# A change to a kernel

A Trainium2 kernel in Tile. Each change is traced through the code before it is run; then its result is given, and at the end why.

## The inputs

From the reference program:

~~~python
D_MODEL = 1024
BATCH = 1
SEQ = 256
DEPTH = 2
DEEPNORM_ALPHA = (2 * DEPTH) ** 0.25
DEEPNORM_BETA = (8 * DEPTH) ** -0.25
LN_EPS = 1e-5
RMS_EPS = 1e-6
NUM_BUCKETS = 32
REL_MAX_DIST = 2048
REL_HEADS = 4
GDN_HEADS = 6
GDN_DK = 128
GDN_DV = 128
GDN_CONV = 4
GDN_CHUNK = 64
GDN_QK = GDN_HEADS * GDN_DK
GDN_V = GDN_HEADS * GDN_DV
SWA_CONFIGS = ((128, 1), (512, 4), (2048, 16))
SWA_GROUPS = len(SWA_CONFIGS)
SWA_HEADS = 4
SWA_HEAD_DIM = 64
SWA_BLOCK = 128
SWA_QKV = SWA_GROUPS * SWA_HEADS * SWA_HEAD_DIM
SWA_OUT = SWA_HEADS * SWA_HEAD_DIM
DIFF_HEADS = 4
DIFF_HEAD_DIM = 64
DIFF_QK = DIFF_HEADS * 2 * DIFF_HEAD_DIM
DIFF_V = DIFF_HEADS * 2 * DIFF_HEAD_DIM
Q_BLOCK = 128
GLA_HEADS = 4
GLA_DK = 64
GLA_DV = 128
GLA_GATE_RANK = 16
GLA_GATE_TAU = 16.0
GLA_CHUNK = 64
GLA_QK = GLA_HEADS * GLA_DK
GLA_V = GLA_HEADS * GLA_DV
D_FF = 2816
FFN_CONV = 3
EVEN_SIZES = (GDN_QK, GDN_QK, GDN_V, GDN_V, GDN_HEADS, GDN_HEADS, SWA_QKV, SWA_QKV, SWA_QKV)
N_MIXERS = 2
def setup_inputs(seed=0):
    out = dict(first_inputs(seed))
    for name, value in second_inputs(seed + 1).items():
        if name != "x":
            out[name + "_2"] = value
    return out
def setup_inputs(seed=0):
    import zlib
    import numpy as np
    out = dict(_drawn_inputs(seed))
    spreads = {}
    factors = {'gdn_norm_w': 3.852,
     'diff_lambda': 3.701,
     'diff_norm_w': 2.851,
     'gla_b_gate': 3.303,
     'gla_norm_w': 3.129,
     'ffn_conv_b': 2.767,
     'ret_gn_g_2': 8.0,
     'router_b_2': 4.097}
    for name, (base, spread) in spreads.items():
        noise = np.random.default_rng([zlib.crc32(name.encode()), seed]).standard_normal(out[name].shape)
        drawn = base * np.exp(spread * noise) if base else spread * noise
        out[name] = jnp.asarray(drawn.astype(out[name].dtype))
    for name, factor in factors.items():
        out[name] = (out[name] * factor).astype(out[name].dtype)
    return out
~~~

## The kernel

This version passes the check below. Parts that the changes do not touch are left out, as marked.

~~~python
import math
from contextlib import ExitStack, contextmanager
import numpy as np
import concourse.bass as bass
import concourse.tile as tile
from concourse import mybir
F32 = mybir.dt.float32
F32R = mybir.dt.float32r
I32 = mybir.dt.int32
U8 = mybir.dt.uint8
AF = mybir.ActivationFunctionType
ALU = mybir.AluOpType
# ... lines 13 to 15 left out
P = 128
S = 256
NT = S // P
D = 1024
KD = D // P
# ... lines 21 to 27 left out
SWA_H = 4
GRP = 3
RET_H = 8
N_EXP = 16
# ... lines 32 to 34 left out
def _consts():
# ... lines 36 to 67 left out
    off, cols, pos = {}, [], 0
# ... lines 69 to 81 left out
    ln = 255 - np.arange(384)
# ... lines 83 to 90 left out
    def __init__(self, gen, slot, ready=None, done=None):
        self.gen, self.slot, self.ready, self.done = gen, slot, ready, done
class Net:
    AHEAD_L = 5
    AHEAD_S = 2
    def __init__(self, ctx, tc, T, log=None):
# ... lines 97 to 105 left out
        self.wp = e(tc.tile_pool(name="wp", bufs=6))
# ... lines 107 to 110 left out
        self.wq = self.lnlast = None
        self.n = 0
        self.flip = 0
# ... lines 114 to 120 left out
        nc.gpsimd.affine_select(
            self.ident, self.ident, pattern=[[-1, P]], compare_op=ALU.not_equal,
            fill=1.0, base=0, channel_multiplier=1,
# ... lines 124 to 150 left out
    def drive(self, filler=None, chains=(), per=1):
        pend, active = list(chains), []
        alive = filler is not None
        def fill(n):
# ... lines 155 to 205 left out
    def bank(self):
        return self.pmm.tile([P, 512], F32, tag="mm", name=self.nm("ps"))
# ... lines 208 to 234 left out
    def cols(self, pool, src, n, m, tag):
        nc = self.nc
        ps = self.bank()
# ... lines 238 to 246 left out
    def wload(self, src, shape, ring="w"):
        i = self.li
        self.li += 1
        if self.rec:
            self.loads.append((src.tensor.name, src.offset, [list(a) for a in src.ap], shape, ring))
        if self.rec:
            self._loads_to(i)
        elif self.wq is None:
            self._loads_to(i + self.AHEAD_L)
        return i
    def _loads_to(self, i):
        while self.lnext <= min(i, len(self.loads) - 1):
            name, off, ap, shape, ring = self.loads[self.lnext]
            if ring == "wq" and self.wq is None:
                break
            n = int(np.prod(shape[1:]))
            pool = self.wp if ring == "w" else self.wq
            t = pool.tile([P, 2048], F32, tag="w", name=self.nm("w"))
            v = t[:, :n]
            if len(shape) == 3:
                v = v.rearrange("p (a b) -> p a b", a=shape[1])
            self.nc.sync.dma_start(v, bass.AP(tensor=self.byname[name], offset=off, ap=ap))
            self.ltile[self.lnext] = v
            self.lnext += 1
    def wtile(self, i):
        return self.ltile[i]
# ... lines 273 to 279 left out
    def _splits_to(self, last, j):
        if not self.rec:
            last = min(last, next(e for e in self.ends if e > j) - 1)
# ... lines 283 to 305 left out
        mm = self.nc.tensor.matmul
        mm(ps, lh, rh, start=first, stop=False)
        mm(ps, lh, rl, start=False, stop=False)
        mm(ps, ll, rh, start=False, stop=last)
# ... lines 310 to 313 left out
    def build_xT(self, xn, cols=None, fill=None):
# ... lines 315 to 339 left out
    def affine(self, out, in_, cols, k, on_act):
        a, b = cols[0][:, k : k + 1], cols[1][:, k : k + 1]
        if on_act:
            self.nc.scalar.activation(out, in_, AF.Identity, scale=a, bias=b)
        else:
            self.nc.vector.tensor_scalar(out, in_, a, b, op0=ALU.mult, op1=ALU.add)
    def projT(self, piece, cut, x, post):
        xh, xl = x
        ps = self.bank()[:, :S]
        wh, wl = self.wsplit(piece, cut)
        ps = ps[: wh.shape[2]]
# ... lines 351 to 386 left out
    def outproj(self, wd, ys, acc, n):
        last = []
# ... lines 389 to 414 left out
    def outproj_ln(self, wd, ys, x, gate=None):
        with self.tc.tile_pool(name=self.nm("op"), bufs=1) as op, self.psum_phase(acc=4, x=1) as self.pc:
            if gate is not None:
                gate = self.ada_gate(op, gate)
            acc = self.newacc()
            self.drive(self.outproj(wd, ys, acc, len(ys)))
            self.ln(op.tile([P, NT, D], F32, name=self.nm("lnt")), x, acc, gate)
# ... lines 422 to 428 left out
        ps = self.bank()
# ... lines 430 to 433 left out
        tt = self.nc.vector.tensor_tensor
# ... lines 435 to 453 left out
    def ln(self, tmp, x, acc, gate=None):
        nc = self.nc
        mvs, rss = [], []
        for t in range(NT):
            r = tmp[:, t, :]
            st = self.sm.tile([P, 2, 6], F32, tag="lnst", name=self.nm("lnst"))
            mv = self.sm.tile([P, 2], F32, tag="lnmv", name=self.nm("lnmv"))
            rs = self.sm.tile([P, 2], F32, tag="lnrs", name=self.nm("lnrs"))
            for h in range(2):
                sl = slice(h * 512, h * 512 + 512)
                a = acc[t][h]
                if gate is not None:
                    nc.vector.tensor_tensor(r[:, sl], a, gate[:, sl], op=ALU.mult)
                    a = r[:, sl]
                nc.vector.scalar_tensor_tensor(r[:, sl], x[:, t, sl], ALPHA, a, op0=ALU.mult, op1=ALU.add)
                nc.vector.bn_stats(st[:, h, :], r[:, sl])
            nc.vector.bn_aggr(mv, st)
            nc.gpsimd.tensor_scalar(rs[:, 0:1], mv[:, 1:2], LN_EPS, None, op0=ALU.add)
            self.rsqrt(rs[:, 0:1], rs[:, 0:1], 1)
            nc.gpsimd.tensor_scalar(rs[:, 1:2], mv[:, 0:1], rs[:, 0:1], -1.0, op0=ALU.mult, op1=ALU.mult)
            mvs.append(mv)
            rss.append(rs)
        for t in range(NT):
            r, mv, rs = tmp[:, t, :], mvs[t], rss[t]
            a = nc.scalar.activation(x[:, t, :512], r[:, :512], AF.Identity, scale=rs[:, 0:1], bias=rs[:, 1:2])
            b = nc.vector.tensor_scalar(x[:, t, 512:], r[:, 512:], mv[:, 0:1], rs[:, 0:1],
                                        op0=ALU.subtract, op1=ALU.mult)
        self.lnlast = (a.ins, b.ins)
# ... lines 482 to 491 left out
    def silu2(self, out, y, tmp):
        self.nc.scalar.activation(tmp, y, AF.Tanh, scale=0.5)
        self.nc.vector.scalar_tensor_tensor(out, tmp, 1.0, y, op0=ALU.add, op1=ALU.mult)
    def ffn(self, layer, xn, x):
# ... lines 496 to 499 left out
        with self.tc.tile_pool(name=self.nm("ffn"), bufs=2) as fp, self.psum_phase(acc=4, x=1) as self.pc:
            acc = self.newacc()
# ... lines 502 to 504 left out
            cw = fp.tile([P, 4, n2], F32, name="ffcw", bufs=1)
# ... lines 506 to 523 left out
            def work():
                pend = []
                for f in range(NFF):
                    if f % 2 == 0:
                        ws = [self.wload(wup[:, :, s, f * P : f * P + 2 * P], [P, KD, 2 * P]) for s in range(2)]
                        wd = self.wload(wdn[:, f : f + 2, :], [P, 2, D])
# ... lines 530 to 538 left out
    def rel_tiles(self, pool):
# ... lines 540 to 542 left out
        oh, line = tmp[:32, :384], tmp[:SWA_H, 384:]
# ... lines 544 to 549 left out
        nc.gpsimd.affine_select(anti, anti, pattern=[[1, P]], compare_op=ALU.not_equal,
                                fill=1.0, base=-(P - 1), channel_multiplier=1)
        yield
        ps = self.bank()
# ... lines 554 to 557 left out
        base = dl[:, :]
# ... lines 559 to 585 left out
    def even_mixer(self, x, n_ada=0):
# ... lines 587 to 591 left out
        with tc.tile_pool(name="em", bufs=2) as gp, self.psum_phase(c0=2, c1=2, x=1) as self.pc:
# ... lines 593 to 633 left out
            def swa_qk(i, b0):
                tl = (qb, kb)[i]
                w = self.wload(win[:, :, o_qb + i * 768 + b0 * P : o_qb + i * 768 + b0 * P + 2 * P],
                               [P, KD, 2 * P])
# ... lines 638 to 641 left out
            def swa_v(g):
                w = self.wload(win[:, :, o_qb + 1536 + g * 256 : o_qb + 1536 + g * 256 + 256], [P, KD, 256])
# ... lines 644 to 648 left out
            def swa_unit(h, t, last):
# ... lines 650 to 659 left out
                for g in range(GRP):
                    blk, po = (g * SWA_H + h) // 2, (h % 2) * 64
# ... lines 662 to 665 left out
                    nc.tensor.matmul(ps[:, o : o + nk], qb[po : po + 64, blk, t * P : t * P + P],
                                     kb[po : po + 64, blk, :nk], start=True, stop=True)
# ... lines 668 to 670 left out
                    elif t == 1 and g == 1:
# ... lines 672 to 675 left out
                    elif t == 1 and g == 2:
# ... lines 677 to 683 left out
                po = self.cb("x")
                for j in range(nb):
                    g, kt = j // (t + 1), j % (t + 1)
                    nc.tensor.matmul(po[:, :64], pT[:, j, :], vb[:, kt, g, h * 64 : h * 64 + 64],
                                     start=j == 0, stop=j == nb - 1)
                nc.vector.tensor_scalar(on_b[:, t, h * 64 : h * 64 + 64], po[:, :64], r, None, op0=ALU.mult)
                yield
                if last:
# ... lines 692 to 723 left out
            for h in range(H):
                chains.append(Chain(lambda h=h: self.gdn_head(gp, h, s3, gs), f"c{h % 2}",
                                    lambda h=h: ("qkv", h) in fl, ("gdn", h)))
            for h in range(SWA_H):
                for t in range(NT):
                    chains.append(Chain(lambda h=h, t=t: swa_unit(h, t, h == SWA_H - 1 and t == 1), "x",
                                        lambda: "swa" in fl))
            for hp in range(0, H, 2):
                chains.append(Chain(lambda hp=hp: pair_end(hp), "f",
# ... lines 733 to 738 left out
    def gdn_scalars(self, mp, o_b, gs):
# ... lines 740 to 743 left out
        w = self.wload(gs["win"][:, :, o_b : o_b + 2 * H], [P, KD, 2 * H])
        z = mp.tile([P, NT, 2 * H], F32, name="gz", bufs=1)
        ab = mp.tile([P, 2 * H], F32, name="alb", bufs=1)
        for i, n in enumerate(("gdn_a_log", "gdn_dt_bias")):
            r = self.lp.tile([P, D], F32, tag="row", bufs=1, name=self.nm("alr"))
# ... lines 749 to 756 left out
        gs["cw"] = self.cols(mp, [(0, 4, T["gdn_conv_w"][0].rearrange("j (b c) -> b j c", c=P))], 18, 4, "gcw")
# ... lines 758 to 763 left out
        nc.scalar.activation(u, u, AF.Exp, scale=-1.0)
        nc.scalar.activation(u, u, AF.Ln, bias=1.0)
        nc.vector.scalar_tensor_tensor(u, z, 0.0, u, op0=ALU.max, op1=ALU.add)
        nc.scalar.activation(beta, u[:, :, :H], AF.Exp, scale=-1.0)
# ... lines 768 to 771 left out
        ps = self.bank()
# ... lines 773 to 789 left out
    def gdn_head(self, gp, h, s3, gs):
        nc = self.nc
        tt, stt, ts = nc.vector.tensor_tensor, nc.vector.scalar_tensor_tensor, nc.vector.tensor_scalar
        mm = nc.tensor.matmul
        c = gs["c"]
        self.flags.add(("go", h))
        bank = lambda: self.cb(f"c{h % 2}")
        if h % 2 == 0:
            gs["on", h] = (gp.tile([P, NT, 2 * P], F32, tag="gon", name=self.nm("gon")),
                           self.sm.tile([P, NT, 2], F32, tag="goss", name=self.nm("goss")))
        on, ss = gs["on", h - h % 2]
        pqk = bank()
        pv = bank()
# ... lines 803 to 817 left out
        for t in range(NT):
            ts(kq[:, 2 * t, :], pqk[:, (2 + t) * P : (3 + t) * P], rn[:, 2 + t : 3 + t], None, op0=ALU.mult)
            ts(kq[:, 2 * t + 1, :], pqk[:, t * P : t * P + P], rn[:, t : t + 1], float(P) ** -0.5,
# ... lines 821 to 824 left out
        pT = bank()
# ... lines 826 to 831 left out
        for t in range(NT):
            ts(vb[:, t, :], pv[:, t * P : t * P + P], gs["hb"][:, t, h : h + 1], None, op0=ALU.mult)
        yield
        pT2 = bank()
        for t in range(NT):
            mm(pT2[:, (1 + t) * P : (2 + t) * P], gs["g"][:, t, h : h + 1].to_broadcast([P, P]), c["U"],
# ... lines 838 to 845 left out
        nc.scalar.activation(dd[:, 0], dd[:, 0], AF.Exp, scale=-1.0)
# ... lines 847 to 849 left out
        pk = bank()
# ... lines 851 to 861 left out
        ps = bank()
# ... lines 863 to 867 left out
        nc.gpsimd.tensor_copy(dt.rearrange("p t a b -> p (t a) b"),
                              self.ident[:, None, :].to_broadcast([P, 2 * NT, P]))
        mask = lambda lv: mk[:, lv : lv + 1, :].to_broadcast([P, NT, 2 * P])
        nc.vector.copy_predicated(df, mask(0), na.rearrange("p t a b -> p t (a b)"))
        yield
        for lv in range(1, 7):
            ps = bank()
# ... lines 875 to 879 left out
            ps = bank()
# ... lines 881 to 890 left out
        pd = bank()
# ... lines 892 to 896 left out
        pe = bank()
# ... lines 898 to 900 left out
        pd = bank()
# ... lines 902 to 904 left out
        pe = bank()
        mm(pe[:, :P], dt[:, 1, 1, :], vb[:, 1, :], start=True, stop=True)
        self.copy(dl[:, 1, :], pe[:, :P])
        po = bank()
        mm(po[:, :P], qk[:, 0, :], dl[:, 0, :], start=True, stop=True)
        yield
        jk = gp.tile([P, P], F32, tag="gjk", name=self.nm("gjk"), bufs=1)
        mm(po[:, P : 2 * P], kqT[:, 4, :], st, start=True, stop=False)
        mm(po[:, P : 2 * P], qk[:, 1, :], dl[:, 1, :], start=False, stop=True)
        for t in range(NT):
            src = po[:, t * P : t * P + P]
# ... lines 916 to 918 left out
    def rms_gate(self, pool, on, ss, nw, n, gate, ys):
# ... lines 920 to 925 left out
        for t in range(NT):
# ... lines 927 to 930 left out
            if gate is not None:
                nc.gpsimd.tensor_tensor(on[:, t, :], on[:, t, :], gate[:, t, :], op=ALU.mult)
# ... lines 933 to 935 left out
    def odd_mixer(self, x, xn, n_ada=0):
# ... lines 937 to 939 left out
        tt, stt = nc.vector.tensor_tensor, nc.vector.scalar_tensor_tensor
        mm = nc.tensor.matmul
        act = nc.scalar.activation
        with tc.tile_pool(name="om", bufs=2) as op, self.psum_phase(d0=1, d1=1, g=3) as self.pc:
            one = lambda shape, nm, dt=F32: op.tile(shape, dt, name=nm, bufs=1)
# ... lines 945 to 948 left out
            self.ln_fix(oo.rearrange("p a t c -> p a (t c)"), xn, 0, 0, 1)
# ... lines 950 to 983 left out
            def gate_proj():
                w = self.wload(win[:, :, 3072:3088], [P, KD, 16])
# ... lines 986 to 989 left out
            def pT(off, dst, scale, flag, b0=0):
                for b in (b0,):
                    w = self.wload(win[:, :, off + b * P : off + b * P + 256], [P, KD, 256])
                    for j in range(2):
                        def post(ps, b=b, j=j):
# ... lines 995 to 997 left out
                            elif scale == 1.0:
                                self.copy(dst[:, b + j, :], ps)
                            else:
                                act(dst[:, b + j, :], ps, AF.Copy, scale=scale)
                            if b + j == dst.shape[1] - 1:
                                fl.add(flag)
                        yield from self.projT(w, lambda v, j=j: v[:, :, j * P : j * P + P], x, post)
            def pN(off, dst, flag, post1, b0):
                for b in (b0,):
                    w = self.wload(win[:, :, off + b * 256 : off + b * 256 + 256], [P, KD, 256])
# ... lines 1008 to 1016 left out
            def gla():
# ... lines 1018 to 1025 left out
                act(uf, uf, AF.Exp, scale=-1.0)
# ... lines 1027 to 1044 left out
                def decay(lv):
# ... lines 1046 to 1049 left out
                    tt(o, v, v[:, :, 0:1, s - 1 : s].to_broadcast([P, 4 * (64 >> lv), 2, s]), op=ALU.subtract)
                    act(dl, dl, AF.Abs)
                    act(dl, dl, AF.Exp, scale=-1.0)
# ... lines 1053 to 1059 left out
                for lv in range(6, -2, -1):
# ... lines 1061 to 1063 left out
                    elif lv == 0:
# ... lines 1065 to 1068 left out
                    for n in range(4):
                        for e in range(2):
                            po = e * 64
                            mm(pa[e][:, n * P : n * P + P], ke[po : po + 64, n, :], qe[po : po + 64, n, :],
                               start=True, stop=True)
                    for e in range(2):
                        nc.vector.copy_predicated(aT[:, e], m[:, None, :].to_broadcast([P, 4, P]),
# ... lines 1076 to 1081 left out
                for b in range(2):
                    act(ke[:, b, :], bv[:, b, 0, :], AF.Exp, scale=-1.0, bias=bv[:, b, 0, P - 1 : P])
# ... lines 1084 to 1094 left out
                for h in range(4):
                    po = (h % 2) * 64
                    mm(ps[po : po + 64, (h // 2) * P : (h // 2) * P + P], kn[:, h // 2, po : po + 64],
# ... lines 1098 to 1119 left out
            def diff_unit(h, t):
# ... lines 1121 to 1127 left out
                stt(sc, ps[:, : 2 * nk].rearrange("p (j k) -> p j k", j=2), 0.125,
                    self.rel[:, h : h + 1, 256 - nk :].to_broadcast([P, 2, nk]), op0=ALU.mult, op1=ALU.add)
# ... lines 1130 to 1153 left out
            def r_post(d, ps):
                self.silu2(d, ps, d)
# ... lines 1156 to 1169 left out
            for h in range(4):
                for t in range(NT):
                    chains.append(Chain(lambda h=h, t=t: diff_unit(h, t), f"d{t}",
                                        lambda: {"dfq", "dfk", "dfv"} <= fl, ("df", h, t)))
            chains.append(Chain(lambda: self.rms_gate(op, onc, ssc, dnw, 4, None, ysc), "f",
# ... lines 1175 to 1177 left out
    def ada_init(self):
        nc, T = self.nc, self.T
        cc = self.cols(self.const, [(0, 1, T["c_2"].rearrange("o (b j c) -> (o b) j c", c=P, j=1))],
                       KD, 1, "adacc").rearrange("p m n -> p (m n)")
        th = self.sm.tile([P, KD], F32, tag="adath", name="adath", bufs=1)
        self.silu2(th, cc, th)
        nc.vector.tensor_scalar(cc, th, 0.5, None, op0=ALU.mult)
        ab = T["ada_b_2"].rearrange("i j (b m c) -> (i j b) m c", c=P, m=1)
        self.adac = self.cols(self.const, [(0, 1, ab)], 96, 1, "adac").rearrange("p m (i b) -> p (m i) b", b=24)
# ... lines 1187 to 1190 left out
    def ada(self, n):
# ... lines 1192 to 1199 left out
        for _ in range(min(n, len(self.adaq))):
            i, c = self.adaq.pop(0)
            w = self.T["ada_w_2"][i // 2, i % 2].rearrange("(k p) c -> p k c", p=P)
            wi = self.wload(w[:, :, c * 256 : c * 256 + 256], [P, KD, 256])
            wt = self.wtile(wi)
            ps = self.bank()
            for k in range(KD):
                q = (k % 4) * 32
                nc.tensor.matmul(ps[q : q + 32, :256], self.adas[:, k : k + 1].to_broadcast([P, 32]),
                                 wt[:, k, :], start=k < 4, stop=k >= 4, tile_position=(0, q))
# ... lines 1210 to 1219 left out
    def ada_gate(self, pool, i):
        g = pool.tile([P, D], F32, tag="adag", bufs=1, name=self.nm("adag"))
        return self.ada_gate_to(g, i)
    def ada_gate_to(self, g, i):
        for a in range(2):
            ps = self.bank()
            for b in range(4):
                self.nc.tensor.matmul(ps[:, b * P : b * P + P],
                                      self.adac[:, i, 16 + 4 * a + b : 17 + 4 * a + b].to_broadcast([P, P]),
                                      self.ident, start=True, stop=True)
            self.copy(g[:, a * 512 : a * 512 + 512], ps)
        return g
    def sb_attention(self, x, xn):
# ... lines 1233 to 1235 left out
        mm, act = nc.tensor.matmul, nc.scalar.activation
        tt, stt = nc.vector.tensor_tensor, nc.vector.scalar_tensor_tensor
        ys = [None] * 8
        with tc.tile_pool(name="sb", bufs=2) as sp, self.psum_phase(z0=2, z1=2, o=1) as self.pc:
            one = lambda shape, nm: sp.tile(shape, F32, name=nm, bufs=1)
            c = self.cload(sp, "TriN", "negones")
            self.ln_fix(one([P, NT, D], "sbfix"), xn, 0, 1, 1)
            msk = one([P, 384], "sbm")
            nc.vector.memset(msk, 0.0)
            for o in (0, 256):
                nc.gpsimd.affine_select(msk[:, o : o + P], msk[:, o : o + P], pattern=[[1, P]],
                                        compare_op=ALU.is_gt, fill=-BIG, base=0, channel_multiplier=-1)
            self.lnset()
            qT, kT, v = one([P, 8, S], "sbq"), one([P, 8, S], "sbk"), one([P, NT, D], "sbv")
            def qk(i, b0):
                dst = (qT, kT)[i]
                w = self.wload(win[:, :, i * D + b0 * P : i * D + b0 * P + 256], [P, KD, 256])
                for b in (b0, b0 + 1):
                    def post(ps, b=b):
                        if i == 0:
                            act(dst[:, b, :], ps, AF.Copy, scale=0.125)
# ... lines 1257 to 1260 left out
            def vp(j):
                w = self.wload(win[:, :, 2 * D + j * 256 : 2 * D + j * 256 + 256], [P, KD, 256])
# ... lines 1263 to 1267 left out
            def pair(b):
# ... lines 1269 to 1275 left out
                for e in range(2):
# ... lines 1277 to 1280 left out
                    act(u, u, AF.Exp, scale=-1.0)
                    act(u, u, AF.Ln, bias=1.0)
                    stt(u, zm, 0.0, u, op0=ALU.max, op1=ALU.add)
                    sps.append(u)
                    zms.append(zm)
# ... lines 1286 to 1295 left out
                po = self.cb("o")
                for a in range(3):
                    for e in range(2):
                        h = 2 * b + e
                        kt, q = ((0, 0), (0, 1), (1, 1))[a]
                        mm(po[e * 64 : e * 64 + 64, q * P : q * P + P], v[:, kt, h * 64 : h * 64 + 64],
                           sps[e][:, (kt + q) * P : (kt + q + 1) * P], start=a < 2, stop=a != 1)
                y = ys[b] = self.newyT()
                self.hilo(y[0], y[1], po[:, :S])
# ... lines 1305 to 1312 left out
    def rot_tables(self, pool):
        nc, T = self.nc, self.T
        ts, stt, act = nc.vector.tensor_scalar, nc.vector.scalar_tensor_tensor, nc.scalar.activation
# ... lines 1316 to 1324 left out
        ts(ang, ang, fr, None, op0=ALU.mult)
        def reduce(out, a, mul, add, unit):
            ts(k, a, mul, add, op0=ALU.mult, op1=ALU.add)
            ts(k, k, M, None, op0=ALU.add)
            ts(k, k, -M, unit, op0=ALU.add, op1=ALU.mult)
# ... lines 1330 to 1334 left out
        for nmt, sh in (("rotc", 0.25), ("rots", 0.0)):
            o = new(nmt)
            reduce(o, ang, 1.0 / TP, sh, 1.0)
            if sh:
                ts(o, o, 0.5 * math.pi, None, op0=ALU.add)
            ts(o, o, 3.1415925, -3.1415925, op0=ALU.min, op1=ALU.max)
            res.append(o)
# ... lines 1342 to 1346 left out
    def retention(self, x, xn):
# ... lines 1348 to 1350 left out
        mm, tt, ts = nc.tensor.matmul, nc.vector.tensor_tensor, nc.vector.tensor_scalar
        ys = [None] * 16
        with tc.tile_pool(name="rt", bufs=2) as rp, self.psum_phase(r=2, o=3) as self.pc:
            self.drive(self.rot_tables(rp))
            cs, sn = self.rot
            self.ln_fix(rp.tile([P, NT, D], F32, name="rtfix", bufs=1), xn, 1, 0, 1)
            dec = [self.cload(rp, f"DEC{h}")[f"DEC{h}"] for h in range(RET_H)]
            st = {}
            def proj_qk(hp):
                for i in range(2):
                    w = self.wload(win[:, :, i * D + hp * P : i * D + hp * P + 256], [P, KD, 256])
# ... lines 1362 to 1376 left out
            def proj_vg(hp, i):
# ... lines 1378 to 1381 left out
                for b in range(2):
                    w = self.wload(win[:, :, (2 + 2 * i) * D + hp * 256 + b * 256 : (2 + 2 * i) * D + hp * 256 + b * 256 + 256],
                                   [P, KD, 256])
                    def post(t, ps, b=b):
# ... lines 1386 to 1388 left out
                        else:
                            self.silu2(d, ps, d)
# ... lines 1391 to 1394 left out
            def pair(hp):
# ... lines 1396 to 1404 left out
                for e in range(2):
# ... lines 1406 to 1408 left out
                    sc.append(s)
# ... lines 1410 to 1412 left out
                for e in range(2):
                    po = self.cb("o")
                    pos.append(po)
                    for kt, t in ((0, 0), (0, 1), (1, 1)):
                        mm(po[:, t * 256 : t * 256 + 256], sc[e][:, (kt + t) * P : (kt + t + 1) * P],
                           v[:, kt, e * 256 : e * 256 + 256], start=kt == 0, stop=kt == t)
                    for t in range(NT):
                        bs = self.sm.tile([P, 6], F32, tag="rbs", name=self.nm("rbs"))
                        nc.vector.bn_stats(bs, po[:, t * 256 : t * 256 + 256])
# ... lines 1422 to 1424 left out
                ts(rs, mv[:, :, 1], LN_EPS, None, op0=ALU.add)
# ... lines 1426 to 1430 left out
                for e in range(2):
                    for t in range(NT):
                        i = 2 * e + t
                        sl = slice(e * 256, e * 256 + 256)
                        ts(on[:, t, sl], pos[e][:, t * 256 : t * 256 + 256], mv[:, i, 0:1], rs[:, i : i + 1],
# ... lines 1436 to 1443 left out
            for hp in range(0, RET_H, 2):
                items.append((None if hp < 4 else (lambda hp=hp: ("rt", hp - 4) in fl), lambda hp=hp: proj_qk(hp)))
                items.append((None if hp < 4 else (lambda hp=hp: ("rt", hp - 4) in fl), lambda hp=hp: proj_vg(hp, 0)))
                items.append((None if hp < 4 else (lambda hp=hp: ("rt", hp - 4) in fl), lambda hp=hp: proj_vg(hp, 1)))
# ... lines 1448 to 1452 left out
    def router(self, mp, hT):
        nc, T = self.nc, self.T
        tt, stt, ts = nc.vector.tensor_tensor, nc.vector.scalar_tensor_tensor, nc.vector.tensor_scalar
        red = nc.vector.tensor_reduce
        mm = nc.tensor.matmul
        E = N_EXP
        new = lambda n, *s: mp.tile([P, NT, *s], F32, tag="r_" + n, name=self.nm("r" + n), bufs=1)
        rw, rb, cst = self.moe_c
        ps = self.bank()
        for k in range(KD):
            q = (k % 4) * 32
            mm(ps[q : q + 32, :S], rw[:, k, :], hT[:, k, :], start=k < 4, stop=k >= 4, tile_position=(0, q))
        lT = mp.tile([P, S], F32, tag="r_lT", name=self.nm("rlT"), bufs=1)
        nc.vector.tensor_copy(lT, ps[:, :S])
        ps = self.bank()
# ... lines 1468 to 1470 left out
        tt(lg, ps[:, : NT * E].rearrange("p (t e) -> p t e", t=NT), rb[:, None, :].to_broadcast([P, NT, E]), op=ALU.add)
        bc = lambda v, n: v.to_broadcast([P, NT, n])
        mx, pr, sm = new("mx", 1), new("pr", E), new("sm", 1)
        red(mx, lg, axis=AX.X, op=ALU.max)
        tt(pr, lg, bc(mx, E), op=ALU.subtract)
        nc.scalar.activation(pr, pr, AF.Exp)
        red(sm, pr, axis=AX.X, op=ALU.add)
        nc.vector.reciprocal(sm, sm)
        tt(pr, pr, bc(sm, E), op=ALU.mult)
# ... lines 1480 to 1488 left out
        tt(m2, m2, lx, op=ALU.max)
        tt(m1, m1, m2, op=ALU.add)
        def first_max(v, n, rk):
# ... lines 1492 to 1494 left out
            tt(oh, oh, rk[:, None, :].to_broadcast([P, NT, n]), op=ALU.mult)
            red(r, oh, axis=AX.X, op=ALU.max)
            tt(oh, oh, bc(r, n), op=ALU.is_equal)
            return m, oh
        _, og = first_max(m1, 4, cst["rk4"])
        ts(og, og, -1.0, BIG, op0=ALU.add, op1=ALU.mult)
        lm = lg.rearrange("p t (g c) -> p t g c", c=4)
        for t in range(NT):
            tt(lm[:, t], lm[:, t], og[:, t, :, None].to_broadcast([P, 4, 4]), op=ALU.add)
# ... lines 1504 to 1510 left out
        tt(w2, v2, m1v, op=ALU.subtract)
        nc.scalar.activation(ex, w2, AF.Exp)
        ts(w1, ex, 1.0, None, op0=ALU.add)
        nc.vector.reciprocal(w1, w1)
        tt(w2, ex, w1, op=ALU.mult)
        comb = new("comb", E)
        tt(comb, sel, bc(w1, E), op=ALU.mult)
        for t in range(NT):
            stt(comb[:, t, :], o2[:, t, :], w2[:, t, :], comb[:, t, :], op0=ALU.mult, op1=ALU.add)
        tt(sel, sel, o2, op=ALU.add)
        ps = self.bank()
# ... lines 1522 to 1526 left out
        slot = new("slot", E)
        stt(slot, ps[:, : 2 * E].rearrange("p (t e) -> p t e", t=NT), 1000.0, sel, op0=ALU.add, op1=ALU.mult)
        ts(slot, slot, -1000.0, None, op0=ALU.add)
# ... lines 1530 to 1533 left out
        for r in range(3):
            ts(ex8[:, r, :], cnt, 64.0 * (r + 1), None, op0=ALU.is_gt)
        tt(ex8[:, 0, :], ex8[:, 0, :], ex8[:, 1, :], op=ALU.add)
        tt(ex8[:, 0, :], ex8[:, 0, :], ex8[:, 2, :], op=ALU.add)
        nc.vector.tensor_copy(exi, ex8[:, 0, :])
        return slot, comb, exi
    def moe_consts(self, pool):
        T, nc = self.T, self.nc
        rw = pool.tile([P, KD, 32], F32, name="rw")
        nc.gpsimd.memset(rw, 0.0)
        nc.gpsimd.dma_start(rw[:, :, :N_EXP], T["router_w_2"].rearrange("(k p) e -> p k e", p=P))
        rb = pool.tile([P, N_EXP], F32, name="rbias")
        src = T["router_b_2"]
        nc.gpsimd.dma_start(rb, bass.AP(tensor=src.tensor, offset=src.offset, ap=[[0, P], [1, N_EXP]]))
        cst = self.cload(pool, "iota64", "rk16", "rk4", "sel16")
        cst.update(self.cload(pool, "Lst"))
        cst["ones"] = self.ones
        self.moe_c = rw, rb, cst
    def moe(self, layer, xn, out=None):
        nc, T, tc = self.nc, self.T, self.tc
        tt, stt, ts = nc.vector.tensor_tensor, nc.vector.scalar_tensor_tensor, nc.vector.tensor_scalar
        mm = nc.tensor.matmul
        ia = 2 * layer + 1
        scale, shift = self.adac[:, ia, 8:16], self.adac[:, ia, :8]
        cols = self.ln_cols(1, layer, 0, ia)
        cst = self.moe_c[2]
        wg = T["moe_w_gate_2"][layer].rearrange("e (k p) f -> e p k f", p=P)
        wu = T["moe_w_up_2"][layer].rearrange("e (k p) f -> e p k f", p=P)
        wd = T["moe_w_down_2"][layer].rearrange("e (k p) d -> e p k d", p=P)
        NP = N_EXP // 2
# ... lines 1564 to 1582 stand in the diff
                for b in range(0, KD, 4):
                    ps = self.bank()
                    for j in range(4):
                        nc.tensor.transpose(ps[:, j * P : j * P + P], xn[:, t, (b + j) * P : (b + j + 1) * P],
                                            self.ident)
                    for j in range(4):
                        self.affine(hT[:, b + j, t * P : t * P + P], ps[:, j * P : j * P + P], cols, b + j, j % 2)
            xh, xl = big("T1", [P, NT, D], F32R), big("T2", [P, NT, D], F32R)
            nc.scalar.activation(xh, xn, AF.Copy)
            nc.gpsimd.tensor_tensor(xl, xn, xh.bitcast(F32), op=ALU.subtract)
# ... lines 1593 to 1614 stand in the diff
                ps = self.bank()
                for pr in range(NP):
                    for t in range(NT):
                        mm(ps[:, 16 * pr : 16 * pr + 16], pf[:, t, pr * P : pr * P + P].bitcast(F32), comb[:, t, :],
                           start=t == 0, stop=t == 1)
                for e in range(2):
                    sl = slice(64 * e, 64 * e + 64)
                    ts(cwt[sl], ps[sl, e : 128 : 18], 0.5, None, op0=ALU.mult)
                for pr in range(0, NP, 2):
                    ps = self.bank()
                    for j in range(2):
                        for t in range(NT):
# ... lines 1627 to 1682 stand in the diff
                    pef = pe.rearrange("p t e s -> p t (e s)")
                    for a in range(2):
                        ps = self.bank()
                        for k in range(4):
                            for t in range(NT):
# ... lines 1688 to 1695 stand in the diff
                    for e in range(2):
                        sl = slice(64 * e, 64 * e + 64)
                        ts(cwo[sl, r : r + 1], ps[sl, 256 + 2 * pr + e : 257 + 2 * pr + e], 0.5, None, op0=ALU.mult)
                    ps = self.bank()
# ... lines 1700 to 1736 stand in the diff
        self.wq = None
class _Recorded(Exception):
    pass
def network(tc, T, log):
    with ExitStack() as ctx:
        net = Net(ctx, tc, T, log)
        nc = net.nc
        x = net.newx()
        nc.sync.dma_start(x, T["x"][0].rearrange("(t p) d -> p t d", p=P))
        with net.segment(8), tc.tile_pool(name="fst", bufs=1) as net.fst:
            net.ln_init()
            net.ada_init()
            ada2 = lambda: [net.ada(n) for n in N_ADA[2:4]]
            xT = net.build_xT(x)
            for layer in range(2):
                if layer == 0:
                    ys = net.even_mixer(xT, N_ADA[0])
                    net.outproj_ln(T["w_out_even"][0], ys, x)
                else:
                    ys = net.odd_mixer(xT, x, N_ADA[1])
                    net.outproj_ln(T["w_out_odd"][0], ys, x)
                xT = net.build_xT(x, net.ln_cols(0, layer, 0), ada2())
                net.ffn(layer, x, xT)
                if layer == 0:
                    xT = net.build_xT(x, net.ln_cols(0, layer, 1), ada2())
        mc = ctx.enter_context(tc.tile_pool(name="mc", bufs=1))
        net.moe_consts(mc)
        with net.segment(8):
            net.drive(net.ada(48))
            xT = net.build_xT(x, net.ln_cols(0, 1, 1, 0))
# ... lines 1767 to 1777 left out
def kernel(**inputs):
# ... lines 1779 to 1781 left out
    def build(log):
        nc = bacc.Bacc("TRN2", target_bir_lowering=False, num_devices=1)
        T = {
            n: nc.dram_tensor(f"in_{n}_dram", a.shape, mybir.dt.from_np(a.dtype), kind="ExternalInput").ap()
            for n, a in arrays.items()
        }
        T["out"] = nc.dram_tensor("out_0_dram", (1, S, D), F32, kind="ExternalOutput").ap()
# ... lines 1789 to 1798 left out
~~~

## The check

Each version is built for the chip and then run in the instruction-level simulator with its race detector on. The run must end, and the outputs must be finite and agree with the reference within bounds. A version can fail by a data race, a semaphore race, a deadlock, NaN or inf, wrong values, a read of memory that it has not written, or a refusal by the build. The simulator fills memory that was never written with NaN and refuses most reads of bytes that still belong to an earlier tile. Tile gives a tile its slot at its first write; tiles of one tag take their slots in the order in which the code first writes them, while other ready work may be reordered; a deadlock over slots is found when the kernel is built.

## Change 1, to the kernel above

~~~diff
--- before.py
+++ after.py
@@ -1564,19 +1564,21 @@
         with tc.tile_pool(name=self.nm("wq"), bufs=8) as self.wq, \
                 tc.tile_pool(name=self.nm("moe"), bufs=1) as mp, \
                 self.psum_phase(acc=4, x=1) as self.pc:
-            pieces = []
+            pieces, nload = {}, 0
+            order = [(0, 0)]
             for pr in range(NP):
-                ps_ = []
-                for m, step in ((wg, 4), (wu, 4), (wd, 2)):
-                    for a in range(2):
-                        for e in range(2):
-                            n = m.shape[3]
-                            j = len(ps_)
-                            ps_.append(self.wload(m[2 * pr + e][:, a * step : a * step + step, :],
-                                                  [P, step, n], ring="w" if j in (0, 1, 10, 11) else "wq"))
-                pieces.append(ps_)
-            first = pieces[0][0]
-            self._loads_to(first + 13)
+                order += [(pr, 1), *([(pr + 1, 0)] if pr < NP - 1 else []), (pr, 2)]
+            for pr, m in order:
+                step, w = (4, 4, 2)[m], (wg, wu, wd)[m]
+                for a in range(2):
+                    for e in range(2):
+                        i = self.wload(w[2 * pr + e][:, a * step : a * step + step, :], [P, step, w.shape[3]],
+                                       ring="w" if nload % 14 < 6 else "wq")
+                        pieces.setdefault((pr, m), []).append(i)
+                        nload += 1
+            end = pieces[NP - 1, 2][-1]
+            self._loads_to(pieces[0, 0][0] + 13)
+            follow = lambda pr, m: self._loads_to(min(pieces[pr, m][-1] + 14, end + 5))
             big = lambda tag, shape, dt=F32: mp.tile(shape, dt, tag=tag, name=self.nm(tag), bufs=1)
             hT = big("T0", [P, KD, S])
             for t in range(NT):
@@ -1593,22 +1595,21 @@
             slot, comb, exi = self.router(mp, hT)
             io = cst["iota64"]
             pg = big("T0", [P, NT, N_EXP, 64], F32R)
-            for t in range(NT):
-                for a in range(2):
-                    tt(pg[:, t, 8 * a : 8 * a + 8, :], io[:, None, :].to_broadcast([P, 8, 64]),
-                   slot[:, t, 8 * a : 8 * a + 8, None].to_broadcast([P, 8, 64]), op=ALU.is_equal)
+            for a, b in ((0, 4), (4, 8), (8, 16)):
+                for t in range(NT):
+                    tt(pg[:, t, a:b, :], io[:, None, :].to_broadcast([P, b - a, 64]),
+                       slot[:, t, a:b, None].to_broadcast([P, b - a, 64]), op=ALU.is_equal)
             pf = pg.rearrange("p t e s -> p t (e s)")
             xg = big("xg", [P, KD, 16 * 64])
-            def gather(a):
+            def gather(a, b):
                 for k in range(KD):
-                    ps = self.bank()
+                    ps = self.bank()[:, : b - a]
                     n = 0
                     for t in range(NT):
                         for v in (xh, xl):
-                            mm(ps, v[:, t, k * P : k * P + P], pf[:, t, a * 512 : a * 512 + 512],
-                               start=n == 0, stop=n == 3)
+                            mm(ps, v[:, t, k * P : k * P + P], pf[:, t, a:b], start=n == 0, stop=n == 3)
                             n += 1
-                    self.affine(xg[:, k, a * 512 : a * 512 + 512], ps, cols, k, k % 2)
+                    self.affine(xg[:, k, a:b], ps, cols, k, k % 2)
             cwt = big("cwt", [P, NP])
             pt = big("pt", [P, NP, S], F32R)
             def back():
@@ -1627,56 +1628,58 @@
                             nc.tensor.transpose(ps[:, j * S + t * P : j * S + t * P + P],
                                                 pf[:, t, (pr + j) * P : (pr + j + 1) * P].bitcast(F32), self.ident)
                     self.copy(pt[:, pr : pr + 2, :].rearrange("p a b -> p (a b)"), ps)
-            gather(0)
+            gather(0, 256)
             acc = self.newacc()
             vals = [nc.values_load(exi[:1, pr : pr + 1], min_val=0, max_val=3) for pr in range(NP)]
-            def up(pr, xs, h, fill=None):
-                wt = [self.wtile(i) for i in pieces[pr]]
-                pg_, pu = self.bank(), self.bank()
-                for m, ps in ((0, pg_), (1, pu)):
-                    for k in range(KD):
-                        for e in range(2):
-                            mm(ps[64 * e : 64 * e + 64, :], xs(k, e), wt[4 * m + 2 * (k // 4) + e][:, k % 4, :],
-                               start=k == 0, stop=k == KD - 1)
-                self.silu2(h, pg_, h)
-                tt(h, h, pu, op=ALU.mult)
+            def up(pr, m, xs):
+                wt = [self.wtile(i) for i in pieces[pr, m]]
+                ps = self.bank()
+                for k in range(KD):
+                    for e in range(2):
+                        mm(ps[64 * e : 64 * e + 64, :], xs(k, e), wt[2 * (k // 4) + e][:, k % 4, :],
+                           start=k == 0, stop=k == KD - 1)
+                return ps
             def flip(h, hT):
                 ps = self.bank()
                 for f in range(4):
                     nc.tensor.transpose(ps[:, f * P : f * P + P], h[:, f * P : f * P + P], self.ident)
                 self.copy(hT.rearrange("p a b -> p (a b)"), ps)
-            def down(pr, hT, ptp, cw, first, last):
-                wt = [self.wtile(i) for i in pieces[pr]]
+            def down(pr, hT, cw, y):
+                wt = [self.wtile(i) for i in pieces[pr, 2]]
                 pd = [self.bank(), self.cb("x")]
                 for f in range(4):
                     for hf in range(2):
                         for e in range(2):
                             mm(pd[hf][64 * e : 64 * e + 64, :], hT[:, f, 64 * e : 64 * e + 64],
-                               wt[8 + 2 * (f // 2) + e][:, f % 2, hf * 512 : hf * 512 + 512],
+                               wt[2 * (f // 2) + e][:, f % 2, hf * 512 : hf * 512 + 512],
                                start=f == 0, stop=f == 3)
-                y = big("T2", [P, 2, D], F32R)
                 for hf in range(2):
                     sl = slice(hf * 512, hf * 512 + 512)
                     nc.scalar.activation(y[:, 0, sl], pd[hf], AF.Copy, scale=cw)
                     stt(y[:, 1, sl], pd[hf], cw, y[:, 0, sl].bitcast(F32), op0=ALU.mult, op1=ALU.subtract)
+            def scatter(ptp, y, first=False, last=False):
                 for t in range(NT):
                     for hf in range(2):
                         for v in range(2):
                             mm(acc[t][hf], ptp[:, t * P : t * P + P], y[:, v, hf * 512 : hf * 512 + 512],
                                start=first and v == 0, stop=last and v == 1)
-            ho = big("ho", [P, 3, 4, P])
+            ho = big("ho", [P, 3, 512])
             po = big("po", [P, 3, S], F32R)
             cwo = big("cwo", [P, 3])
-            def extra_up(pr, r):
+            xo = {}
+            def extra_gate(pr, r=0):
                 with tc.If(vals[pr] > r):
                     so = slot[:, :, 2 * pr : 2 * pr + 2]
                     ts(so, so, -64.0, None, op0=ALU.add)
                     if pr == 0:
-                        xo, pe = xg[:, :, 512 : 512 + P], xg[:, 0, 640:896]
+                        xo[r] = xg[:, :, 512 + r * P : 640 + r * P]
+                    elif r < 2:
+                        if r == 0:
+                            xo["room"] = big("T0", [P, 2, KD, P])
+                        xo[r] = xo["room"][:, r]
                     else:
-                        room = big("T0", [P, NT * D])
-                        xo, pe = room[:, :D].rearrange("p (k c) -> p k c", k=KD), room[:, D : D + 256]
-                    pe = pe.rearrange("p (t e s) -> p t e s", t=NT, e=2)
+                        xo[r] = fin[:, 1, :].rearrange("p (k c) -> p k c", k=KD)
+                    pe = big("pe", [P, NT, 2, 64])
                     for t in range(NT):
                         tt(pe[:, t], io[:, None, :].to_broadcast([P, 2, 64]),
                            so[:, t, :, None].to_broadcast([P, 2, 64]), op=ALU.is_equal)
@@ -1688,8 +1691,8 @@
                                 mm(ps[:, k * P : k * P + P], xn[:, t, (4 * a + k) * P : (4 * a + k + 1) * P],
                                    pef[:, t, :], start=t == 0, stop=t == 1)
                         for k in range(4):
-                            ts(xo[:, 4 * a + k, :], ps[:, k * P : k * P + P], scale[:, 4 * a + k : 4 * a + k + 1],
-                               shift[:, 4 * a + k : 4 * a + k + 1], op0=ALU.mult, op1=ALU.add)
+                            self.affine(xo[r][:, 4 * a + k, :], ps[:, k * P : k * P + P],
+                                        cols if pr == 0 else (scale, shift), 4 * a + k, k % 2)
                     ps = self.bank()
                     for t in range(NT):
                         mm(ps[:, 256:272], pef[:, t, :], comb[:, t, :], start=t == 0, stop=t == 1)
@@ -1700,37 +1703,59 @@
                     for t in range(NT):
                         nc.tensor.transpose(ps[:, t * P : t * P + P], pef[:, t, :], self.ident)
                     self.copy(po[:, r, :], ps[:, :S])
-                    h = big("h", [P, 512])
-                    up(pr, lambda k, e: xo[:, k, 64 * e : 64 * e + 64], h)
-                    flip(h, ho[:, r])
+                    ps = up(pr, 0, lambda k, e: xo[r][:, k, 64 * e : 64 * e + 64])
+                    self.silu2(ho[:, r, :], ps, ho[:, r, :])
+                    if r < 2:
+                        extra_gate(pr, r + 1)
+            def extra_up(pr, r=0):
+                with tc.If(vals[pr] > r):
+                    ps = up(pr, 1, lambda k, e: xo[r][:, k, 64 * e : 64 * e + 64])
+                    tt(ho[:, r, :], ho[:, r, :], ps, op=ALU.mult)
+                    flip(ho[:, r, :], ho[:, r, :].rearrange("p (f c) -> p f c", f=4))
                     if r < 2:
                         extra_up(pr, r + 1)
-            def extra_down(pr, r):
+            def extra_down(pr, r=0):
                 with tc.If(vals[pr] > r):
-                    down(pr, ho[:, r], po[:, r, :], cwo[:, r : r + 1], False, False)
+                    y = big("T0", [P, 2, D], F32R)
+                    down(pr, ho[:, r, :].rearrange("p (f c) -> p f c", f=4), cwo[:, r : r + 1], y)
+                    scatter(po[:, r, :], y)
                     if r < 2:
                         extra_down(pr, r + 1)
+            def gate_up(pr):
+                ps = up(pr, 0, lambda k, e: xg[:, k, (2 * pr + e) * 64 : (2 * pr + e) * 64 + 64])
+                h = big("h", [P, 512])
+                self.silu2(h, ps, h)
+                extra_gate(pr)
+                follow(pr, 0)
+                return h
+            h = gate_up(0)
             for pr in range(NP):
-                base = pieces[pr][0]
-                self._loads_to(base + 13)
-                h, hT = big("h", [P, 512]), big("hT", [P, 4, P])
-                up(pr, lambda k, e: xg[:, k, (2 * pr + e) * 64 : (2 * pr + e) * 64 + 64], h)
-                flip(h, hT)
-                extra_up(pr, 0)
+                ps = up(pr, 1, lambda k, e: xg[:, k, (2 * pr + e) * 64 : (2 * pr + e) * 64 + 64])
+                tt(h, h, ps, op=ALU.mult)
+                if pr == 0:
+                    gather(256, 512)
+                extra_up(pr)
+                follow(pr, 1)
                 if pr == 0:
                     back()
-                    gather(1)
+                    gather(512, 1024)
                     self.ln_fix(big("T1", [P, NT, D]), xn, 1, layer, 0)
-                self._loads_to(min(base + 19, pieces[-1][-1]))
-                main = lambda: down(pr, hT, pt[:, pr, :], cwt[:, pr : pr + 1], pr == 0, pr == NP - 1)
+                    fin = big("T1", [P, NT, D])
+                    self.ada_gate_to(fin[:, 0, :], ia)
+                elif pr > 1:
+                    scatter(pt[:, pr - 1, :], y)
+                hT = big("hT", [P, 4, P])
+                flip(h, hT)
                 if pr < NP - 1:
-                    main()
-                extra_down(pr, 0)
-                if pr == NP - 1:
-                    main()
-            gate = big("T2", [P, D])
-            self.ada_gate_to(gate, ia)
-            self.ln(big("T0", [P, NT, D]), xn, acc, gate)
+                    h = gate_up(pr + 1)
+                y = big("T2", [P, 2, D], F32R)
+                down(pr, hT, cwt[:, pr : pr + 1], y)
+                if pr == 0:
+                    scatter(pt[:, pr, :], y, first=True)
+                extra_down(pr)
+                follow(pr, 2)
+            scatter(pt[:, NP - 1, :], y, last=True)
+            self.ln(big("T0", [P, NT, D]), xn, acc, fin[:, 0, :])
             if out is not None:
                 self.ln_fix(big("T1", [P, NT, D]), xn, 1, layer, 1)
                 nc.sync.dma_start(out, xn)
~~~

### Trace

1. Diff in order.
- Loads: `pieces` is now keyed `(pr, m)`. Order is (0,0), then (pr,1), (pr+1,0), (pr,2); ring "w" for `nload % 14 < 6`. `follow` prefetches to last+14, capped at `end + 5`. Pools wp (6 slots) and wq (8 slots), tag "w".
- `pg` is built in expert ranges 0-4, 4-8, 8-16; `gather(a, b)` takes columns and a sliced bank.
- `up` does one matrix; `down` takes `y`; `scatter` is split off into `acc`.
- `ho` becomes [P, 3, 512]. Extras become `extra_gate`, `extra_up`, `extra_down`. `xo` sits in `xg` (pr 0), tag "T0" `room` (r < 2) or `fin[:, 1]` (r = 2). New tag "pe".
- `extra_down` allocates its own `y` on tag "T0".
- The loop is software-pipelined: `gate_up(pr + 1)` runs before `down(pr)` and `extra_down(pr)`. `fin` takes "T1" and holds the ada gate.

2. Load indices by hand. `order` has 24 entries of 4 loads, 96 in all: (0,0) is 0-3, (0,1) 4-7, (1,0) 8-11, (0,2) 12-15, ..., (7,0) 80-83, (6,2) 84-87, (7,1) 88-91, (7,2) 92-95. The rings hold 6 + 8 = 14 tiles and the pattern repeats each 14, so load i reuses the slot of i-14. `follow(0, 0)` reaches load 17, which reuses the slot of load 3, already read by `up(0, 0)` and by `extra_gate(0)`. A middle call, `follow(3, 1)`, again frees exactly up to its own last piece. Inside the 96 the counts close.

3. Past the end: are the w slots free there? The last w tiles are 84-89, so a following ring-"w" load 96 would reuse 84 and 97 would reuse 85. `follow(7, 0)` goes to 83 + 14 = 97, before `down(6)` and `extra_down(6)` have read 84-87. Whether loads 96 and 97 exist and which ring they use is in left-out lines, so this remains a possible slot problem only.

4. Gathers. `gather(0, 256)` needs experts 0-3, `gather(256, 512)` experts 4-7, `gather(512, 1024)` experts 8-15; all of `pg` is written beforehand. A bank slice is 256 or 512 columns, at most 2 KiB. Main gate 0 reads columns 0-127 and gate 1 reads 128-255, both written by the first gather. Pair 2 reads 256-383, written in iteration 0. This closes.

5. Pair 0 extras use `xg[:, :, 512 : 896]` at most. They are written in `extra_gate(0)` and read in `extra_up(0)`; `gather(512, 1024)` overwrites them afterwards in code order, and Tile tracks the overlap. `pg` still holds T0 then, and pair 0 takes no `room`. This closes.

6. T1 and T2. `xh` and `xl` are last read in `gather(512, 1024)`; the `ln_fix` tile and then `fin` take T1 after it. `fin` is bound before `gate_up(1)`, the first call that can use `fin[:, 1]`. For T2, `y` of pr 0 is scattered at once, `y` of pr 1 at pr 2, and `y` of pr 7 after the loop, always before the next `down` writes T2. The `first` flag falls on pr 0 and `last` on the final scatter, so accumulation order closes.

7. T0 has `bufs=1`. Its users in iteration 0 after `back()` and the last gather release `pg` are, in code order:
- `gate_up(1)` → `extra_gate(1)`: `xo["room"] = big("T0", [P, 2, KD, P])`, first written by `self.affine(xo[r][:, 4 * a + k, :], ...)`.
- `extra_down(0)`: `y = big("T0", [P, 2, D], F32R)`, first written by `nc.scalar.activation(y[:, 0, sl], ...)`.
- iteration 1, `extra_up(1)`: `up(pr, 1, lambda k, e: xo[r][:, k, ...])`, which reads `room`.

Does `room` lose its last reader before `y` needs the slot? No. Both r = 0 and r = 1 of `extra_up(1)` read `room` after `extra_down(0)` in the code. Writes to a tag come in code order, so `y` must wait for the release of `room`, and that release depends on `extra_up(1)`.

8. Could the scheduler move `extra_up(1)` ahead of `extra_down(0)`? `extra_up(1)` executes `tt(ho[:, r, :], ho[:, r, :], ps, op=ALU.mult)` and then flips into the same `ho`. `extra_down(0)` reads `ho[:, r, :]` as its stationary operand. `ho` is one tile allocated once, so the write in `extra_up(1)` must follow that read. Thus `extra_down(0)` waits for T0, T0 waits for `extra_up(1)`, and `extra_up(1)` waits for `extra_down(0)`. The cycle closes.

9. Does the run-time branch avoid it? `vals[pr]` is a device value, while the If bodies are traced and given slots whatever its value. So overflow counts do not matter. The same pattern recurs for pr 1 to 6; iteration 7 has no `gate_up(8)` and is clean. The first meeting is at pr 0.

10. A second fault on the same path: `extra_gate(pr + 1)` writes `ho[:, r]`, `po[:, r]` and `cwo` before `extra_down(pr)` reads them for pair pr. In code order those reads belong to pair pr + 1's data whenever both pairs overflow, so values would be wrong. That depends on routing counts and needs a built kernel.

11. Remaining spots briefly. `pe` is 256 floats per partition; `self.affine` gets a scale/shift pair of [P, 8] views, matching its `cols[0][:, k : k + 1]` indexing. Its two branches run on ScalarE and VectorE, which the Trainium skill's PSUM page allows to read PSUM.

12. Weighing: the T0 cycle rests on printed lines and is independent of data, so it comes ahead of the wrong `ho` contents and of the uncertain end+5 prefetch. The forecast is that slot allocation for the first `extra_down` never completes and the build reports a deadlock.

Verdict before the run: it deadlocks (chance of passing: 3 in 100).

### Result

The version deadlocked.

~~~text
DeadlockException: Deadlock detected!
Tile w_2113_12400 (needed by I-12401, InstDMACopy from kernel.py::268) is waiting for a slot of tag 'w' of pool 'wp' (bufs=6); all of that tag's slots are held by w_2032_11788, w_2033_11790, w_2034_11792, w_2035_11794, w_2051_11937, w_2052_11939.
Tile T0_2102_12301 (needed by I-12300, BassTileConditionalBlock from kernel.py::1718) is waiting for a slot of tag 'T0' of pool 'moe_1944' (bufs=1); all of that tag's slots are held by T0_2076_12085.
Tile w_2111_12396 (needed by I-12397, InstDMACopy from kernel.py::268) is waiting for a slot of tag 'w' of pool 'wq_1943' (bufs=8); all of that tag's slots are held by w_1953_11269, w_1954_11271, w_2053_11941, w_2054_11943, w_2095_12261, w_2096_12263, w_2097_12265, w_2098_12267.
If the tiles on a line above must be live at the same time, raise bufs= for their tag or give some of them another tag.
  line 1821, in kernel: nc = build(log)
  line 1814, in build: with tile.TileContext(nc) as tc:
~~~

## Trying a fix

Steps 7 and 8 found this: T0_2102_12301 is the first `extra_down` tile, T0_2076_12085 is `room`; both w waits follow from it. The repair must put `extra_gate(pr + 1)` after `extra_down(pr)`, which also cures step 10's `ho`, `po`, `cwo`; separate copies would cost space.

~~~diff
--- before.py
+++ after.py
@@ -1726,8 +1726,8 @@
                 h = big("h", [P, 512])
                 self.silu2(h, ps, h)
-                extra_gate(pr)
-                follow(pr, 0)
                 return h
             h = gate_up(0)
+            extra_gate(0)
+            follow(0, 0)
             for pr in range(NP):
                 ps = up(pr, 1, lambda k, e: xg[:, k, (2 * pr + e) * 64 : (2 * pr + e) * 64 + 64])
@@ -1754,4 +1754,7 @@
                     scatter(pt[:, pr, :], y, first=True)
                 extra_down(pr)
+                if pr < NP - 1:
+                    extra_gate(pr + 1)
+                    follow(pr + 1, 0)
                 follow(pr, 2)
             scatter(pt[:, NP - 1, :], y, last=True)
~~~

Each pair's `room` is read before its `extra_down` takes T0, and the next `room` comes after. The main gate stays pipelined. `follow(pr, 1)` already reaches six loads past the last piece of (pr, 2), so delaying `follow(pr + 1, 0)` starves nothing. Remaining risks are `room` living across several If blocks, the loads up to `end + 5` in left-out phases, and values the deadlock hid. These seem smaller than the chance of a clean run. Chance of passing: 80 in 100.

The patched version passed the check.

The run confirms that moving `extra_gate(pr + 1)` and its `follow` behind `extra_down(pr)` removes the cycle; the patched version was not run on a chip. It cures the fault. The next pair's extra gate no longer comes before this pair's down stage, while the main gate stays ahead. The run does not show whether neighbouring pairs overflowed, so step 10 rests on code. The word "must" in the try is too strong for the deadlock alone: a tag of its own for the `y` of `extra_down`, if SBUF has room, would also take away the T0 edge, but would leave step 10.

## Why change 1 failed

The rule that decides is Tile's slot rule, given in the check's text: first writes of one tag keep code order, and with one slot each waits for the release of the tile before it. Before the change, the overflow tile `room` was made and last read inside one `extra_up` call, and the `y` of `down` stood on T2. Bank order adds a second back edge: `extra_up(1)` and `extra_down(0)` both take tiles of tag "mm", first written in code order.

On a chip. The build stops while the instructions are being ordered, so no program exists and nothing reaches a chip.

The trace in hindsight. Steps 7 and 8 decided it and hold. The message confirms the T0 edge; the `ho` edge is read from the code. Step 8 did not count the "mm" bank order, a second edge.

Step 3 rested on left-out lines; its loads 96 and 97 play no part in the message, where the waiting loads are 26 and 28. The patched version keeps the cap `end + 5` and builds, so that doubt is no deadlock there.

Step 10's fault is read from the code and no run shows it. In the patched version `extra_gate(pr + 1)` stands after `extra_down(pr)`, so `ho`, `po` and `cwo` are read for their own pair before they are overwritten.

To carry over. When a loop is software-pipelined so that a tile of a bufs=1 tag is made for the next trip, list every other tile of that tag requested before the early tile's last reader, and ask whether that reader must follow the request. Check too which single scratch tiles the early stage overwrites before the current trip has read them.
